# A change to a kernel

A Trainium2 kernel in raw Bass. Each change is traced through the code before it is run; then its result is given, and at the end why.

## The inputs

From the reference program:

~~~python
D_MODEL = 1024
BATCH = 1
SEQ = 1024
DEPTH = 2
DEC_BATCH = 8
DEC_SEQ = 4
PAST_LEN = 2048
PAGE_SIZE = 128
N_A_LAYERS = DEPTH // 2
N_B_LAYERS = DEPTH - N_A_LAYERS
GLA_HEADS = 4
GLA_DK = D_MODEL // (2 * GLA_HEADS)
GLA_DV = D_MODEL // GLA_HEADS
GLA_QK = GLA_HEADS * GLA_DK
GLA_VD = GLA_HEADS * GLA_DV
GLA_GATE_RANK = 16
GLA_GATE_TAU = 16.0
GLA_CHUNK = 64
GLA_SPLITS = (GLA_QK, 2 * GLA_QK, 2 * GLA_QK + GLA_VD, 2 * GLA_QK + 2 * GLA_VD)
GLA_IN = 2 * GLA_QK + 2 * GLA_VD + GLA_GATE_RANK
ATT_HEAD_DIM = 64
ATT_HEADS = D_MODEL // ATT_HEAD_DIM
ATT_KV_HEADS = max(1, ATT_HEADS // 8)
ATT_GROUP = ATT_HEADS // ATT_KV_HEADS
D_ATT = ATT_HEADS * ATT_HEAD_DIM
KV_W = ATT_KV_HEADS * ATT_HEAD_DIM
WINDOW = 128
WIN_BUF = min(WINDOW, PAST_LEN)
N_BUCKETS = 32
MAX_DISTANCE = 128
D_FF = 2816
CONV_W = 3
EPS = 1e-6
kernel_name = 'yoco_gla_swa_sink_convffn_step'
_drawn_inputs = setup_inputs
def setup_inputs(seed: int = 0) -> dict:
    key = jax.random.key(seed)
    keys = list(jax.random.split(key, 32))
    def nrm(shape, scale):
        return scale * jax.random.normal(keys.pop(), shape, jnp.float32)
    def gain(shape):
        return 1.0 + 0.05 * jax.random.normal(keys.pop(), shape, jnp.float32)
    out = {}
    out['x_prompt'] = nrm((BATCH, SEQ, D_MODEL), 1.0)
    out['x_sample'] = nrm((DEC_BATCH, DEC_SEQ, D_MODEL), 1.0)
    out['state_gla'] = nrm((N_A_LAYERS, DEC_BATCH, GLA_HEADS, GLA_DK, GLA_DV), 0.5)
    out['cache_conv'] = nrm((DEPTH, DEC_BATCH, CONV_W - 1, D_FF), 1.0)
    out['cache_k_win'] = nrm((DEC_BATCH, WIN_BUF, ATT_KV_HEADS, ATT_HEAD_DIM), 1.0)
    out['cache_v_win'] = nrm((DEC_BATCH, WIN_BUF, ATT_KV_HEADS, ATT_HEAD_DIM), 1.0)
    out['g_mix_pre'] = gain((DEPTH, D_MODEL))
    out['g_mix_post'] = gain((DEPTH, D_MODEL))
    out['g_ffn_pre'] = gain((DEPTH, D_MODEL))
    out['g_ffn_post'] = gain((DEPTH, D_MODEL))
    out['w_in_a'] = nrm((N_A_LAYERS, D_MODEL, GLA_IN), D_MODEL ** -0.5)
    out['w_gate_up'] = nrm((N_A_LAYERS, GLA_GATE_RANK, GLA_QK), GLA_GATE_RANK ** -0.5)
    out['b_gate'] = nrm((N_A_LAYERS, GLA_QK), 0.1)
    out['g_gla_out'] = gain((N_A_LAYERS, GLA_DV))
    out['w_out_a'] = nrm((N_A_LAYERS, GLA_VD, D_MODEL), GLA_VD ** -0.5)
    out['g_kv'] = gain((D_MODEL,))
    out['w_kv'] = nrm((D_MODEL, 2 * KV_W), D_MODEL ** -0.5)
    out['rel_bias'] = nrm((N_BUCKETS, ATT_HEADS), 0.5)
    out['w_q_b'] = nrm((N_B_LAYERS, D_MODEL, D_ATT), D_MODEL ** -0.5)
    out['sinks'] = nrm((N_B_LAYERS, ATT_HEADS), 0.5)
    out['w_o_b'] = nrm((N_B_LAYERS, D_ATT, D_MODEL), D_ATT ** -0.5)
    out['w_up'] = nrm((DEPTH, D_MODEL, 2 * D_FF), D_MODEL ** -0.5)
    out['conv_w'] = nrm((DEPTH, CONV_W, D_FF), CONV_W ** -0.5)
    out['conv_b'] = nrm((DEPTH, D_FF), 0.02)
    out['w_down'] = nrm((DEPTH, D_FF, D_MODEL), D_FF ** -0.5)
    return out
def setup_inputs(seed=0):
    import zlib
    import numpy as np
    out = dict(_drawn_inputs(seed))
    spreads = {}
    factors = {'sinks': 8.0, 'conv_b': 3.24}
    for name, (base, spread) in spreads.items():
        noise = np.random.default_rng([zlib.crc32(name.encode()), seed]).standard_normal(out[name].shape)
        drawn = base * np.exp(spread * noise) if base else spread * noise
        out[name] = __import__('jax').numpy.asarray(drawn.astype(out[name].dtype))
    for name, factor in factors.items():
        out[name] = (out[name] * factor).astype(out[name].dtype)
    return out
~~~

## The kernel

This version passes the check below. Parts that the changes do not touch are left out, as marked.

~~~python
import math
from contextlib import ExitStack
import numpy as np
import concourse.bass as bass
from concourse import mybir
fp32 = mybir.dt.float32
fp32r = mybir.dt.float32r
bf16 = mybir.dt.bfloat16
ALU = mybir.AluOpType
ACT = mybir.ActivationFunctionType
AX = mybir.AxisListType
P = 128
D = 1024
KT = D // P
SEQ, NB, LS = 1024, 8, 4
SAMP = NB * LS
T = SEQ + SAMP
# ... lines 18 to 20 left out
CH = 128
NCHUNK = SEQ // CH
TAU = 16.0
LEVELS = (64, 32, 16, 8)
FINE = 8
GATE_FLOOR = -20.0 * TAU
HD, NQ, NKV = 64, 16, 2
WIN = 128
# ... lines 29 to 33 left out
UW = UP + NB * (2 + LS)
# ... lines 35 to 51 left out
HP = 512
HB = HP // WIN
HUW = 2 + HP + NB * (2 + LS)
# ... lines 55 to 137 left out
def build(nc, wall, xT, gains, ffnpar, wgate, state, kcT, vc, ck, cv, onehot, masks, smask, bmask,
# ... lines 139 to 146 left out
    with ctx:
# ... lines 148 to 183 left out
        KD = place("gkd", [P, HB, P], offset=KD_AT)
# ... lines 185 to 193 left out
        QT, KTl = (QT0, QT1), (KT0, KT1)
# ... lines 195 to 199 left out
        V = place("gv", [P, HB + 1, DV])
# ... lines 201 to 208 left out
        S = place("gstate", [P, H, DV])
        KDS = place("gkd_s", [P, P])
        SB = place("gstates", [P, NB, DV])
        MLEV = place("mlev", [P, 5, CH], bf16)
        SCM = place("scan_masks", [P, 2, WM], bf16)
        SMASK = place("smask_t", [SAMP, SAMP], bf16)
        BMASK = place("bmask_t", [P, 2])
        QSP = place("gq_spread", [P, NB * (SAMP + LS)])
        VREP = place("gv_four_times", [P, 2, P])
        XS = place("go_by_token", [P, DV])
        SEL = place("select", [P, SAMP])
# ... lines 220 to 226 left out
        SS = place("scores", [P, 2, 2, NBW])
# ... lines 228 to 235 left out
        QS = place("q_sample", [P, 4, SAMP])
# ... lines 237 to 239 left out
        BM4 = place("s_mask", [P, NB])
        SM4 = place("s_mask_new", [P, SAMP])
        SKS = place("s_sinks", [P, NKV * 2])
        KV_AT = at[0]
        KCG = place("kcg", [P, NB, WIN])
        VCG = place("vcg", [P, NB, HD])
        SX = place("s_scores", [P, T])
        PX = place("s_probs_t", [P, NB, P])
        PXN = place("s_probs_new_t", [SAMP, P])
# ... lines 249 to 263 left out
        PS = ctx.enter_context(nc.psum_tensor("banks", [P, 8, 512], fp32))
# ... lines 265 to 278 left out
        dn_full, dn_add = sem("down_full"), sem("down_added")
# ... lines 280 to 286 left out
        lv_d, lv_e, lv_qk, lv_pe, lv_m, lv_a = (sem(f"level_{x}") for x in ("diff", "exp", "qk", "scores", "masked", "added"))
# ... lines 288 to 305 left out
        sn, sk, sf, sa, es, rc, sc = (sem("att_" + x) for x in ("sinks_negated", "sink", "scores", "biased", "exp", "rden", "scaled"))
        tf, te, of, xh, xl = (sem("att_" + x) for x in ("pt", "pt_copied", "o", "hi", "lo"))
        xsn, xsf, xsa, xsb, xex, xrc, xsc, xtf, xte, xof, xoh, xol = (
            sem("samp_" + x) for x in ("scores_new", "scores", "biased", "masked", "exp", "rden", "scaled", "pt", "pt_copied", "o", "hi", "lo"))
# ... lines 310 to 364 left out
        def project(pe, X, b, c, bank, full, ks=range(KT)):
# ... lines 366 to 400 left out
        def part(m):
            return slice(m * KH, (m + 1) * KH)
# ... lines 403 to 435 left out
        def pair(y):
            return slice(2 * y, 2 * y + 2)
# ... lines 438 to 521 left out
        LV = (4, 0, 1, 2, 3)
# ... lines 523 to 525 left out
        DVE_GLA = ({("states", 0): ("F0",), ("sums", 0): ("F1",), ("states", 1): ("n0a", "n0b"), ("sums", 1): ("l0a",),
                    ("scores", 2): ("l0b",), ("states", 2): ("n1a", "n1b"), ("sums", 2): ("l1a",), ("start", 3): ("l1b",)},
                   {("states", 0): ("f0",), ("sums", 0): ("f1",), ("states", 1): ("s0", "s1", "a0", "a1"),
                    ("sums", 1): ("s2", "s3", "a2", "a3"), ("states", 2): ("F0",), ("sums", 2): ("F1",),
                    ("scores", 3): ("n0a", "n0b"), ("states", 3): ("l0a", "l0b", "n1a", "n1b"), ("squares", 3): ("l1a", "l1b")})
# ... lines 531 to 535 left out
        def four_times(x):
            return x.unsqueeze(1).broadcast_to([P, 4, SAMP])
        def levels_of(buf, L):
            v = buf[:, 0:HP].rearrange("p (n s) -> p n s", s=2 * L)
            return v[:, :, 0:L], v[:, :, L:2 * L], v[:, :, L - 1:L]
        def pe_gla(pe):
# ... lines 542 to 557 left out
            def key(u, ks):
                X = u // H
                pe.wait_ge(w_lo, BLK["k", u] + 1)
                for c in range(len(CHUNKS[X])):
                    if X and ks is not SECOND:
                        pe.wait_ge(qk_ev, QK["q", u, c])
                    project(pe, X, BLK["k", u], c, (5, 4 + c)[X], qk_full, ks)
            def value(u, t, ks):
                X = u // H
                pe.wait_ge(w_lo, BLK["v", u, t] + 1)
                for c in range(len(CHUNKS[X])):
                    project(pe, X, BLK["v", u, t], c, 2 * t + c, v_full_, ks)
            pe.wait_ge(glr_one, 1)
            query(0, ALL)
            gates(0)
            key(0, ALL)
            value(0, 0, ALL)
            value(0, 1, ALL)
            def turn(u):
                X, h = divmod(u, H)
                more = u + 1 < TURNS
                def outgate(t, ks):
                    pe.wait_ge(w_lo, BLK["r", u, t] + 1)
                    for c in range(len(CHUNKS[X])):
                        if t and X:
                            pe.wait_ge(r_ev, VR[u, 0, c])
                        project(pe, X, BLK["r", u, t], c, 4 + (c if X else t), r_full, ks)
                def level(s):
                    pe.wait_ge(lv_qk, 5 * u + s + 1)
                    if s >= 2:
                        pe.wait_ge(lv_m, 5 * u + s - 1)
                    elif u:
# ... lines 590 to 596 stand in the diff
                        last = nc.tensor.matmul(PS[0:SAMP, 3, 0:SAMP], KTl[0][:, x], QT[0][:, x], start=True, stop=True)
                    last.then_inc(lv_pe, 1)
                def by_token():
                    pe.wait_ge(v_ev_, VR[u, 1, len(CHUNKS[X]) - 1])
                    if u in SUMS_AT:
                        pe.wait_ge(ms_done, NORMS[SUMS_AT[u]])
                    for i in range(HB):
                        for d in range(2):
                            last = nc.tensor.transpose(PS[:, i // 2, (i % 2) * DV + d * P:(i % 2) * DV + (d + 1) * P],
                                                       O[:, d, i * CH:(i + 1) * CH], ident[:])
                    if X:
                        for d in range(2):
                            last = nc.tensor.transpose(PS[:, 2, d * P:(d + 1) * P], VREP[:, d], ident[:])
                    last.then_inc(vt_full, 1)
                def keys_by_token():
                    pe.wait_ge(in_k, u + 1)
                    pe.wait_ge(lv_m, 5 * u + 4)
                    for c in range(HB):
                        last = nc.tensor.transpose(PS[:, 7, c * CH:(c + 1) * CH], KTl[1][:, c * CH:(c + 1) * CH], ident[:])
                    if X:
                        last = nc.tensor.transpose(PS[:, 3, P:2 * P], KREP[:], ident[:])
                    last.then_inc(kd_full, 1)
                def state_deltas():
                    pe.wait_ge(kd_ev, u + 1)
                    pe.wait_ge(vt_ev, u + 1)
                    for c in range(HB):
                        nc.tensor.matmul(PS[:, c // 2, (c % 2) * DV:(c % 2 + 1) * DV], KD[:, c], V[:, c],
                                         start=True, stop=True).then_inc(ds_full, 1)
                def outputs(c):
                    x = slice(c * CH, (c + 1) * CH)
                    if c == 0:
                        pe.wait_ge(lv_a, 4 * u + 4)
# ... lines 629 to 632 left out
                    for d in range(2):
                        out = PS[:, 2 + c // 2, 2 * d * CH + (c % 2) * CH:2 * d * CH + (c % 2 + 1) * CH]
                        last = nc.tensor.matmul(out, V[:, c, d * P:(d + 1) * P], AT[:, x], start=True, stop=not inter)
                        if inter:
                            before = S[:, h, d * P:(d + 1) * P] if c == 0 else SV[:, c - 1, d * P:(d + 1) * P]
                            last = nc.tensor.matmul(out, before, QT[1][:, x], start=False, stop=True)
                    last.then_inc(o_full, 1)
                def sample_outputs():
                    pe.wait_ge(s_upd, 4 * u + 4)
                    pe.wait_ge(si_in, 16 * h + 16)
                    for b in range(NB):
                        j = 32 * (b % 4)
                        nc.tensor.matmul(PS[j:j + SAMP, 0, 0:DV], QSP[:, b * SAMP:(b + 1) * SAMP], SB[:, b],
                                         start=(b < 4), stop=(4 < b), skip_group_check=True)
                    nc.tensor.matmul(PS[0:SAMP, 0, 0:DV], AT[0:SAMP, HP:HP + SAMP], V[0:SAMP, HB, :],
                                     start=False, stop=True, skip_group_check=True).then_inc(xs_full, 1)
                def sample_outputs_by_feature():
                    pe.wait_ge(xs_ev, h + 1)
                    for d in range(2):
                        last = nc.tensor.matmul(PS[:, d, 0:SAMP], XS[:, d * P:(d + 1) * P], SEL[:], start=True, stop=True)
                    last.then_inc(os_full, 1)
                def sample_deltas(first, end):
# ... lines 655 to 657 left out
                    for b in range(first, end):
                        if b >= 2:
                            pe.wait_ge(ss_upd, 8 * h + b - 1)
                        j = SAMP * (b % 4)
                        nc.tensor.matmul(PS[:, 6 + b % 2, 0:DV], KDM[j:j + SAMP, b // 4], V[j:j + SAMP, HB, :],
# ... lines 663 to 747 left out
        def dve_gla(dve):
# ... lines 749 to 768 left out
            def distance(u, s):
                X, n = u // H, LV[s]
# ... lines 771 to 778 left out
                        last = nc.vector.tensor_tensor(o, f, f[:, :, 1:2].broadcast_to(list(f.shape)), ALU.subtract)
                    last.then_inc(lv_d, 1)
                    return
                dve.wait_ge(lv_qk, 5 * u + s)
                left, right, ref = levels_of(Z, LEVELS[n])
                tl, tr, _ = levels_of(T1, LEVELS[n])
                shape = list(left.shape)
                nc.vector.tensor_tensor(tl, ref.broadcast_to(shape), left, ALU.subtract)
                nc.vector.tensor_tensor(tr, right, ref.broadcast_to(shape), ALU.subtract).then_inc(lv_d, 1)
            def decayed(u, s):
                X, n = u // H, LV[s]
                dve.wait_ge(lv_e, 5 * u + s + 1)
                if s == 0:
                    x = slice(0, WX[X])
                    nc.vector.tensor_tensor(QT[0][:, x], Q[:, x], QT[0][:, x], ALU.mult)
                    nc.vector.tensor_tensor(KTl[0][:, x], K[:, x], KTl[0][:, x], ALU.mult).then_inc(lv_qk, 1)
                    return
                L = LEVELS[n]
                tl, tr, _ = levels_of(T1, L)
                nc.vector.tensor_tensor(levels_of(QT[s % 2], L)[1], levels_of(Q, L)[1], tr, ALU.mult)
                nc.vector.tensor_tensor(levels_of(KTl[s % 2], L)[0], levels_of(K, L)[0], tl, ALU.mult).then_inc(lv_qk, 1)
            def masked(u, s):
                X, n = u // H, LV[s]
                dve.wait_ge(lv_pe, 5 * u + s + 1)
                if s == 0:
                    if X:
                        nc.vector.tensor_tensor(AT[0:SAMP, HP:WM], PS[0:SAMP, 3, 0:SAMP], SMASK[:], ALU.mult)
                    nc.vector.tensor_tensor(AT[:, 0:HP].rearrange("p (c i) -> p c i", i=CH),
                                            PS[:, 6].rearrange("p (c i) -> p c i", i=CH),
                                            MLEV[:, n:n + 1].broadcast_to([P, HB, CH]), ALU.mult).then_inc(lv_m, 1)
                    return
                if s > 2:
                    dve.wait_ge(lv_a, 4 * u + s - 2)
# ... lines 812 to 818 stand in the diff
                L = LEVELS[LV[s]]
                a = levels_of(AT, L)[1]
                dve.wait_ge(lv_m, 5 * u + s + 1)
                if s > 1:
                    dve.wait_ge(lv_a, 4 * u + s - 1)
                nc.vector.tensor_tensor(a, a, TM[:, s % 2].rearrange("p (n s) -> p n s", s=L), ALU.add).then_inc(lv_a, 1)
            dve.wait_ge(m0c_in, 16 * 11)
            rest_after(dve, ("glr", 0))
            rest_after(dve, ("q", 0))
            minus_abs(0)
            log_sigmoid(0)
            running_sums(0)
            distance(0, 0)
            dve.wait_ge(qk_ev, QK["k", 0, 0])
            rest_after(dve, ("k", 0))
            decayed(0, 0)
            distance(0, 1)
            for t in range(2):
                rest_after(dve, ("v", 0, t))
            def turn(u):
                X, h = divmod(u, H)
                more = u + 1 < TURNS
                W = WX[X]
                if u:
                    dve.wait_ge(dn_full, dn_end(("gla", u - 1)))
                    for t in range(2):
                        rest_after(dve, ("o", u - 1, t))
                for step in gla_steps(DVE_GLA, u, "start"):
                    dve_step(dve, *step)
                def samples(first, end):
                    for b in range(first, end):
# ... lines 850 to 856 stand in the diff
                masked(u, 0)
                decayed(u, 2)
                distance(u, 3)
                masked(u, 1)
                decayed(u, 3)
                added(u, 1)
                rest_after(dve, ("r", u, 0))
                distance(u, 4)
                masked(u, 2)
                decayed(u, 4)
                added(u, 2)
                dve.wait_ge(lv_qk, 5 * u + 5)
                f = Z[:, 0:HP].rearrange("p (n s) -> p n s", s=CH)
                o = T1[:, 0:HP].rearrange("p (n s) -> p n s", s=CH)
                last = nc.vector.tensor_tensor(o, f[:, :, CH - 1:CH].broadcast_to(list(f.shape)), f, ALU.subtract)
                if X:
                    f = Z[:, HP:WM].rearrange("p (n s) -> p n s", s=LS)
                    o = T1[:, HP:WM].rearrange("p (n s) -> p n s", s=LS)
                    last = nc.vector.tensor_tensor(o, f[:, :, LS - 1:LS].broadcast_to(list(f.shape)), f, ALU.subtract)
                last.then_inc(in_d, 1)
                masked(u, 3)
                added(u, 3)
                rest_after(dve, ("r", u, 1))
                dve.wait_ge(in_e, u + 1)
                if X:
                    nc.vector.tensor_tensor(KREP[:].rearrange("p (j s) -> p j s", j=4), four_times(K[:, HP:WM]),
                                            four_times(T1[:, HP:WM]), ALU.mult)
                nc.vector.tensor_tensor(KTl[1][:, 0:HP], K[:, 0:HP], T1[:, 0:HP], ALU.mult).then_inc(in_k, 1)
                if X:
                    dve.wait_ge(qs_zero, 1)
                    if h:
                        dve.wait_ge(xs_full, h)
                    nc.vector.tensor_tensor(QSP[:].rearrange("p (b s) -> p b s", b=NB)[:, :, 0:LS],
                                            Q[:, HP:WM].rearrange("p (b s) -> p b s", b=NB),
                                            QT[1][:, HP:WM].rearrange("p (b s) -> p b s", b=NB), ALU.mult)
                nc.vector.tensor_tensor(QT[1][:, 0:HP], Q[:, 0:HP], QT[1][:, 0:HP], ALU.mult).then_inc(in_q, 1)
# ... lines 893 to 896 left out
                for step in gla_steps(DVE_GLA, u, "scores"):
# ... lines 898 to 902 left out
                for c in range(HB):
# ... lines 904 to 908 left out
                    if c == HB - 1:
# ... lines 910 to 913 left out
                    after = SV[:, c] if c < HB - 1 else S[:, h]
# ... lines 915 to 931 left out
                if X:
                    samples(4, NB)
# ... lines 934 to 966 left out
        def act_gla(act):
# ... lines 968 to 1000 left out
            def level(u, s):
# ... lines 1002 to 1004 left out
                else:
                    x = slice(0, WX[u // H])
                    if u:
                        act.wait_ge(o_full, 4 * u)
                    nc.scalar.activation(QT[0][:, x], T1[:, x], ACT.Exp, scale=1.0 / TAU)
                    nc.scalar.activation(KTl[0][:, x], T1[:, x], ACT.Exp, scale=-1.0 / TAU).then_inc(lv_e, 1)
            def values(u, t):
                if u:
                    act.wait_ge(gq_l, u)
                for c, (o, w_) in enumerate(CHUNKS[u // H]):
                    act.wait_ge(v_full_, VR[u, t, c])
                    last = nc.scalar.activation(O[:, t, o:o + w_], PS[:, 2 * t + c, 0:w_], ACT.Copy)
                    if o + w_ > HP:
                        last = nc.scalar.activation(VREP[:, t].rearrange("p (j s) -> p j s", j=4),
                                                    four_times(PS[:, 2 * t + c, w_ - SAMP:w_]), ACT.Copy)
                    last.then_inc(v_ev_, 1)
# ... lines 1021 to 1029 left out
            for t in range(2):
                values(0, t)
                values_done(0, t)
            level(0, 1)
            def turn(u):
# ... lines 1035 to 1057 left out
                if X:
                    last = nc.scalar.activation(V[:, HB], PS[:, 2, 0:DV], ACT.Copy)
# ... lines 1060 to 1066 left out
                nc.scalar.activation(EL[:, 0:HB], Z[:, CH - 1:HP:CH], ACT.Exp, scale=1.0 / TAU)
                if X:
                    nc.scalar.activation(EL[:, 8:16], Z[:, HP + LS - 1:WM:LS], ACT.Exp, scale=1.0 / TAU)
                nc.scalar.activation(QT[1][:, 0:W], Z[:, 0:W], ACT.Exp, scale=1.0 / TAU).then_inc(in_e, 1)
# ... lines 1071 to 1085 left out
                def kept(i):
                    act.wait_ge(o_full, 4 * u + 2 * i + 2)
                    nc.scalar.activation(O[:, :, 2 * i * CH:2 * (i + 1) * CH],
# ... lines 1089 to 1097 left out
                if X:
                    act.wait_ge(os_full, h + 1)
                    nc.scalar.activation(O[:, :, HP:WM], PS[:, 0:2, 0:SAMP], ACT.Copy).then_inc(os_ev, 1)
# ... lines 1101 to 1128 left out
                if more:
                    level(u + 1, 0)
                    values(u + 1, 0)
                    values(u + 1, 1)
# ... lines 1133 to 1167 left out
        def pe_ffn_tile(pe, f, t):
# ... lines 1169 to 1188 left out
            if f == 1 and t == KV_TILE + 2:
                pe.wait_ge(kv_ev, KVF[0, 1, 0])
                pe.wait_ge(dn_add, dn_end((f, t // 2 - 1)))
                for i in range(HB):
# ... lines 1193 to 1313 left out
        def act_ffn(act, l):
# ... lines 1315 to 1347 left out
            for f, t in ffn_tiles(l):
# ... lines 1349 to 1369 left out
                if f == 1 and t == KV_TILE + 2:
                    act.wait_ge(kt_full, 1)
                    nc.scalar.activation(VTOK[:, 0:HB].rearrange("p a n -> p (a n)"), PS[:, 6], ACT.Copy).then_inc(kt_ev, 1)
# ... lines 1373 to 1394 left out
        NIT, PAIRS, WINDOWS = 16 * HB, 16, 8
        def it_of(g):
            q, i = divmod(g, HB)
            X = q // 8
            return X, q, i, HB * X + i, (WIN if g % (8 * HB) % HB == 0 and X == 0 else 0)
# ... lines 1400 to 1417 left out
        def pass_at(s):
            return (2, 1) if s < NIT // 2 else (3, 0)
        def pe_att(pe):
# ... lines 1421 to 1437 left out
                        if q >= 11 and q % 2 and c == 0:
                            pe.wait_ge(xsa, 3 * (k - 5) + 3)
                    project(pe, X, BLK["aq", X, p], c, 5 + c if q else 0, q_full, ks)
            def scores(g):
                X, q, i, blk, x0 = it_of(g)
                if i == 0:
                    pe.wait_ge(q_ev, AQ[X, q % 8, len(CHUNKS[X]) - 1])
                    if g in (0, NIT // 2):
                        pe.wait_ge(kg_in[X], 16 * 2 * NKV)
                if g:
                    pe.wait_ge(sa, g)
                for e in range(2):
                    x = slice(64 * e, 64 * e + 64)
                    last = nc.tensor.matmul(PS[:, e, x0:2 * WIN], Q1[x, q % 2, i * WIN:(i + 1) * WIN],
                                            KG[x, q % 8 // 4, (blk - 1) * WIN + x0:(blk + 1) * WIN], start=True, stop=True)
                last.then_inc(sf, 1)
            def transposed(g):
                X, q, i, blk, x0 = it_of(g)
                pe.wait_ge(sc, g + 1)
                if g:
                    pe.wait_ge(te, g)
                for e in range(2):
                    for k in range(x0 // WIN, 2):
                        m = 2 * e + k
                        last = nc.tensor.transpose(PS[:, 2, m * P:(m + 1) * P], EX[:, g % 3, e, k * WIN:(k + 1) * WIN],
                                                   ident[:])
                last.then_inc(tf, 1)
            def values(g):
                X, q, i, blk, x0 = it_of(g)
                pe.wait_ge(te, g + 1)
                if g >= 2 and g % 2 == 0:
                    pe.wait_ge(xl, g // 2)
# ... lines 1470 to 1477 stand in the diff
            def downs(k, units):
                _, X, d = group(k)
                for t in range(2):
                    pe.wait_ge(w_lo, BLK["ao", X, d, t] + 1)
                if units[0] == 0:
                    pe.wait_ge(xl, 4 * k + 4)
                    if X:
                        pe.wait_ge(xol, d + 1)
                    if k == 0:
                        pe.wait_ge(ms_done, NORMS[2, "kv", 1])
                    elif k == 1:
                        pe.wait_ge(kv_ev, KVF[1, 1, 1])
                    else:
                        pe.wait_ge(q_ev, AQ[1, min(2 * k - 4, 7), 1])
                    if k in (4, 6):
                        pe.wait_ge(ms_done, NORMS[3, "post" if k == 4 else "pre", 0])
                for m in units:
                    down_unit(pe, X, group(k), m, [BLK["ao", X, d, t] for t in range(2)],
                              [OH1[:, (2 * k + t) % 3] for t in range(2)], [OL1[:, (2 * k + t) % 3] for t in range(2)],
                              down_bank(k, m), 3)
            def keys_values(x, ks):
                pe.wait_ge(al_done, 2 * ACTS[2, "kv", 1] - (ks is FIRST))
                pe.wait_ge(w_lo, BLK["kv", 1, x] + 1)
                pe.wait_ge(dn_add, dn_end(group(0)))
                for c in range(2):
                    if x:
                        pe.wait_ge(kv_ev, KVF[1, 0, c])
                    project(pe, 1, BLK["kv", 1, x], c, 6 + c, kv_full, ks)
            def by_token(r):
                pe.wait_ge(kv_ev, KVF[1, 1, 1])
                pe.wait_ge(q_ev, AQ[0, 6, 0])
                pe.wait_ge(kt_ev, 1 + r)
                tiles = [(VTT, i) for i in range(HB)] if r == 0 else [(VTT, HB), (KTT, HB - 1), (KTT, HB)]
                for x, (src, i) in enumerate(tiles):
                    n = P if i < HB else SAMP
                    last = nc.tensor.transpose(PS[0:n, 5, x * P:(x + 1) * P], src[:, i * P:i * P + n], ident[:])
                last.then_inc(kt_full, 1)
            def s_query(d, e):
                return QS[64 * e:64 * e + 64, 2 * d % 4:2 * d % 4 + 2].rearrange("p t m -> p (t m)")
            def s_scores(d, half):
                if half:
                    pe.wait_ge(xsa, 3 * d + 2)
                else:
                    pe.wait_ge(kc_in, 32 * (d // 2) + 32)
                    pe.wait_ge(q_ev, AQ[1, min(2 * d + 2, 7), 1])
                for e in range(2):
                    x = slice(64 * e, 64 * e + 64)
                    last = nc.tensor.matmul(PS[x, 5, :], s_query(d, e),
                                            KCG[x, 4 * half:4 * half + 4].rearrange("p b k -> p (b k)"), start=True, stop=True)
                last.then_inc(xsf, 1)
            def s_new(d):
                pe.wait_ge(qs_ev, 2 * d + 2)
                for e in range(2):
                    x = slice(64 * e, 64 * e + 64)
                    last = nc.tensor.matmul(PS[x, 4, 2 * WIN:2 * WIN + SAMP], s_query(d, e), KG[x, d // 2, SEQ:T],
                                            start=True, stop=True)
                last.then_inc(xsn, 1)
            def s_transposed(d, r):
                pe.wait_ge(xsc, d + 1)
                if r:
                    pe.wait_ge(xte, 3 * d + r)
                elif d:
                    pe.wait_ge(dn_add, dn_end(group(d + 3)))
                else:
                    pe.wait_ge(dn_add, dn_end(group(3)))
                for b in range(4 * r, 4 * r + 4) if r < 2 else ():
                    last = nc.tensor.transpose(PS[:, 7, b % 4 * P:(b % 4 + 1) * P], SX[:, b * WIN:(b + 1) * WIN], ident[:])
                if r == 2:
                    last = nc.tensor.transpose(PS[0:SAMP, 7, 0:P], SX[:, SEQ:T], ident[:])
                last.then_inc(xtf, 1)
# ... lines 1548 to 1557 stand in the diff
            query(0, ALL)
            pe_ffn_downs(pe, 1, FG - 1)
            pe.wait_ge(kt_ev, 1)
            for s in range(NIT + 4):
                k, w = divmod(s, 8)
                d = k - 4
                if s < NIT:
# ... lines 1565 to 1570 stand in the diff
                    if w in FIRST_QUERIES:
                        query(*FIRST_QUERIES[w])
                elif w < 2 and k < 8:
                    query(2 * k + 1, (FIRST, SECOND)[w])
                elif w < 4 and k < 7:
                    if k == 3 and w == 2:
                        pe.wait_ge(al_done, 2 * ACTS[2, "mix", 1])
                    query(2 * k + 2, (FIRST, SECOND)[w - 2])
                if s in KV_AT:
                    keys_values(*KV_AT[s])
                if w >= 4 and 1 <= k < 8:
                    units = len(down_units((k - 1) // 4)) // 4
# ... lines 1583 to 1590 stand in the diff
                    if w in (4, 5) and d < 4:
                        s_scores(d, w - 4)
                    if w < 3 and d:
                        s_transposed(d - 1, w)
                    if w == 3 and d:
                        s_values(d - 1)
                if s in PE_AT:
                    if SUM_BANK[s] == 3:
                        pe.wait_ge(dn_add, dn_end(group(k - 2)))
                    pe_step(pe, *pass_at(s), PE_AT[s], SUM_BANK[s])
                if s == NIT:
                    pe.wait_ge(sa, NIT)
                elif s == NIT + 2:
                    pe.wait_ge(te, NIT)
                if s >= NIT:
                    pe_first_block(pe, 2, "u" if w < 2 else "val", (FIRST, SECOND)[w % 2])
            downs(7, range(len(down_units(1))))
        def dve_att(dve):
            rest_after(dve, ("aq", 0, 0))
            dve_ffn_adds(dve, 1, FG - 1)
            for t in range(2):
                rest_after(dve, ("d", 1, FG - 1, t))
            dve.wait_ge(a_c_in, 16 * 3)
            dve.wait_ge(sn, 1)
            nc.vector.tensor_scalar(SKS[:], SKS[:], -1.0, None, ALU.mult).then_inc(sn, 1)
            dve.wait_ge(sn, 2)
            def biased(g):
                X, q, i, blk, x0 = it_of(g)
                u, r = g % 2, g % 8
                if i < 2:
                    if g >= 2:
                        dve.wait_ge(es, g - 1)
# ... lines 1623 to 1629 left out
                for e in range(2):
                    last = nc.vector.tensor_tensor_reduce(SS[:, u, e, x0:2 * WIN], PS[:, e, x0:2 * WIN], BI[:, q % 2, e, x0:], -1.0,
# ... lines 1632 to 1637 left out
            def lo(g):
                X, q, i, blk, x0 = it_of(g)
                x = slice((i - 1) * WIN, (i + 1) * WIN)
# ... lines 1641 to 1649 left out
            def s_new(d):
                dve.wait_ge(xsn, d + 1)
                dve.wait_ge(sb_in[d % 2], 64 * (d // 2) + 64)
                if d:
                    dve.wait_ge(xtf, 3 * d)
                nc.vector.tensor_tensor(SX[:, SEQ:T].rearrange("p (b k) -> p b k", b=NB),
                                        PS[:, 4, 2 * WIN:2 * WIN + SAMP].rearrange("p (b k) -> p b k", b=NB),
                                        SBC[:, d % 2, WIN:WIN + LS].unsqueeze(1).broadcast_to([P, NB, LS]), ALU.add).then_inc(xsa, 1)
            def s_add(d, half):
                dve.wait_ge(xsf, 2 * d + half + 1)
                nc.vector.tensor_tensor(SX[:, 512 * half:512 * half + 512].rearrange("p (b k) -> p b k", b=4),
                                        PS[:, 5].rearrange("p (b k) -> p b k", b=4),
                                        SBC[:, d % 2, 0:WIN].unsqueeze(1).broadcast_to([P, 4, WIN]), ALU.add).then_inc(xsa, 1)
            def s_masked(d):
                dve.wait_ge(xsa, 3 * d + 3)
                nc.vector.tensor_tensor_reduce(SX[:, 0:SEQ].rearrange("p (b k) -> p b k", b=NB),
                                               SX[:, 0:SEQ].rearrange("p (b k) -> p b k", b=NB), bc(BM4[:], WIN), -1.0,
                                               SKS[:, d:d + 1], ALU.add, ALU.min, SST[:, 0:1]).then_inc(xsb, 1)
                dve.wait_ge(xsb, 2 * d + 1)
                nc.vector.tensor_tensor_reduce(SX[:, SEQ:T], SX[:, SEQ:T], SM4[:], -1.0, SST[:, 0:1], ALU.add, ALU.min,
                                               SST[:, 1:2]).then_inc(xsb, 1)
            def s_scaled(d):
                dve.wait_ge(xex, d + 1)
                nc.vector.tensor_tensor(SST[:, 4:5], SST[:, 4:5], SST[:, 5:6], ALU.add).then_inc(xrc, 1)
                dve.wait_ge(xrc, 2 * d + 1)
                nc.vector.reciprocal(SST[:, 6:7], SST[:, 4:5]).then_inc(xrc, 1)
                dve.wait_ge(xrc, 2 * d + 2)
                nc.vector.tensor_scalar(SX[:], SX[:], SST[:, 6:7], None, ALU.mult).then_inc(xsc, 1)
            def s_lo(d):
                dve.wait_ge(xoh, d + 1)
                for t in range(2):
                    slot = (2 * (d + 4) + t) % 3
                    last = nc.vector.tensor_tensor(OL1[:, slot, HP:WM], PS[:, 7, SAMP * t:SAMP * t + SAMP],
                                                   OH1[:, slot, HP:WM].bitcast(fp32), ALU.subtract)
                last.then_inc(xol, 1)
            for s in range(NIT + 4):
                k, w = divmod(s, 8)
                d = k - 4
                if 1 <= s <= NIT:
                    divided(s - 1)
                if s >= 4 and s % 2 == 1:
                    lo(s - 4)
                if s < NIT:
                    biased(s)
                for q in range(1, PAIRS):
                    if QUERY_DONE[q] + 1 == s:
                        rest_after(dve, ("aq", q // 8, q % 8))
                if s in (19, 20):
                    rest_after(dve, ("kv", 1, s - 19))
                if w < 2 and k >= 2:
                    rest_after(dve, ("ao", (k - 2) // 4, (k - 2) % 4, w))
                if w >= 4 and 1 <= k < 8:
                    units = len(down_units((k - 1) // 4)) // 4
                    adds(k - 1, range((w - 4) * units, (w - 3) * units))
                if d >= 0:
                    if w == 3 and d:
                        s_lo(d - 1)
                    elif w == 5:
                        s_new(d)
                        s_add(d, 0)
                    elif w == 6:
                        s_add(d, 1)
                        s_masked(d)
                    elif w == 7 and d < 4:
                        s_scaled(d)
                if s in DVE_AT:
                    for name in DVE_AT[s]:
                        dve_step(dve, *pass_at(s), name)
                if s in (18, 22):
                    for z in range(2):
                        dve_norm(dve, 2, "mix", 1, (s - 18) // 4, z)
                if s in (21, 24):
                    for z in range(2):
                        dve_lo(dve, 2, "mix", 1, (s - 21) // 3, z)
            rest_after(dve, ("u", 2, 0))
            rest_after(dve, ("val", 2, 0))
            adds(7, range(len(down_units(1))))
            for t in range(2):
                rest_after(dve, ("ao", 1, 3, t))
        def act_att(act):
            def query(q):
                X, p = divmod(q, 8)
                if q >= 2:
                    act.wait_ge(sf, HB * (q - 1))
                for c, (o, w_) in enumerate(CHUNKS[X]):
                    act.wait_ge(q_full, AQ[X, p, c])
                    if X and c:
                        if p >= 4:
                            act.wait_ge(xsf, 2 * ((p - 4) // 2) + 2)
                        nc.scalar.activation(QS[:, p % 4], PS[:, 5 + c, w_ - SAMP:w_], ACT.Copy, scale=HD ** -0.5).then_inc(qs_ev, 1)
                    nc.scalar.activation(Q1[:, q % 2, o:o + w_], PS[:, 5 + c if q else 0, 0:w_], ACT.Copy, scale=HD ** -0.5).then_inc(q_ev, 1)
                round_after(act, ("aq", X, p))
            def bias(q):
                act.wait_ge(sa, HB * (q - 1))
                for e in range(2):
                    act.dma_start(BI[:, q % 2, e], bias_of(q, e)).then_inc(bi_in[q % 2], 16)
            def exps(g):
                X, q, i, blk, x0 = it_of(g)
# ... lines 1748 to 1752 left out
                for e in range(2):
                    last = nc.scalar.activation(EX[:, g % 3, e, x0:], SS[:, u, e, x0:], ACT.Exp, bias=ST[:, r, 2 + e:3 + e],
                                                scale=-1.0, accum_out=ST[:, r, 4 + e:5 + e])
                last.then_inc(es, 1)
            def scaled(g):
                X, q, i, blk, x0 = it_of(g)
                act.wait_ge(rc, g + 1)
                for e in range(2):
                    x = EX[:, g % 3, e, x0:2 * WIN]
                    last = nc.scalar.activation(x, x, ACT.Copy, scale=ST[:, g % 8, 6 + e:7 + e])
                last.then_inc(sc, 1)
            def turned(g):
                X, q, i, blk, x0 = it_of(g)
# ... lines 1766 to 1769 left out
                if x0:
# ... lines 1771 to 1774 left out
            def hi(g):
                X, q, i, blk, x0 = it_of(g)
                x = slice((i - 1) * WIN, (i + 1) * WIN)
# ... lines 1778 to 1789 left out
            def by_token(r):
                act.wait_ge(kt_full, 2 + r)
                if r == 0:
                    nc.scalar.activation(VTOK[:, HB:2 * HB].rearrange("p a n -> p (a n)"), PS[:, 5], ACT.Copy).then_inc(kt_ev, 1)
                else:
                    nc.scalar.activation(VTOK[0:SAMP, 8], PS[0:SAMP, 5, 0:P], ACT.Copy)
                    nc.scalar.activation(KTOK[:, 0], PS[:, 5, P:2 * P], ACT.Copy)
                    nc.scalar.activation(KTOK[0:SAMP, 1], PS[0:SAMP, 5, 2 * P:3 * P], ACT.Copy).then_inc(kt_ev, 1)
# ... lines 1798 to 1801 left out
            def s_turned(d, r):
# ... lines 1803 to 1805 left out
                if r < 2:
                    nc.scalar.activation(PX[:, 4 * r:4 * r + 4].rearrange("p b n -> p (b n)"), PS[:, 7], ACT.Copy).then_inc(xte, 1)
                else:
                    nc.scalar.activation(PXN[:], PS[0:SAMP, 7, 0:P], ACT.Copy).then_inc(xte, 1)
            def s_hi(d):
                act.wait_ge(xof, d + 1)
                act.wait_ge(dn_full, dn_end(group(d + 3)))
                for t in range(2):
                    last = nc.scalar.activation(OH1[:, (2 * (d + 4) + t) % 3, HP:WM], PS[:, 7, SAMP * t:SAMP * t + SAMP], ACT.Copy)
# ... lines 1815 to 1823 left out
            for s in range(NIT + 4):
# ... lines 1825 to 1828 left out
                if 1 <= s <= NIT:
                    scaled(s - 1)
                if s < NIT:
                    exps(s)
                if 2 <= s < NIT + 2:
# ... lines 1834 to 1850 left out
                if s % HB == 0 and HB <= s < NIT - HB:
                    bias(s // HB + 1)
# ... lines 1853 to 1863 left out
        def sp_sample_bias(sp, d):
            if d >= 2:
                sp.wait_ge(xsa, 3 * (d - 2) + 3)
            for t in range(2):
                for e in range(2):
                    y = 64 * e + 32 * t
                    sp.dma_start(SBC[y:y + 32, d % 2], bass.AP(r_dram.tensor, (4 * d + 2 * t + e) * (P * RL) + (WIN - 1),
                                                               [[0, NB], [RL - 1, LS], [1, WIN + LS]])).then_inc(sb_in[d % 2], 16)
# ... lines 1872 to 1877 left out
        def sp_windows(sp):
# ... lines 1879 to 1881 left out
            for dst, tile, old in ((vwin_s, VTOK[0:SAMP, 8], cv), (kwin_s, KTOK[0:SAMP, 1], ck)):
                for b in range(NB):
# ... lines 1884 to 1890 left out
        def sp_value_cache(sp, n):
            if n:
                sp.wait_ge(xof, 2 * n)
            sp.dma_start(VCG[:], vc[:, :, 64 * n:64 * n + 64]).then_inc(vc_in, 16)
# ... lines 1895 to 1935 left out
        def _(sp):
# ... lines 1937 to 1948 left out
            for j in range(4):
                x = slice(j * SAMP, (j + 1) * SAMP)
                sp.dma_start(BMASK[x], bmask[:, j:NB:4], allow_slow_non_contiguous=True).then_inc(m0c_in, 16)
                sp.dma_start(SEL[x], ident_in[0:SAMP, 0:SAMP]).then_inc(m0c_in, 16)
# ... lines 1953 to 2145 left out
def _constants():
# ... lines 2147 to 2158 left out
    j, i = np.arange(CH)[:, None], np.arange(CH)[None, :]
    masks = np.zeros((CH, 5, CH), np.float32)
    for n, L in enumerate(LEVELS):
        masks[:, n] = (j // (2 * L) == i // (2 * L)) & (j % (2 * L) < L) & (i % (2 * L) >= L)
    masks[:, 4] = (j // FINE == i // FINE) & (j <= i)
    j, i = np.arange(SAMP)[:, None], np.arange(SAMP)[None, :]
    same = (j // LS == i // LS)
    smask = (same & (j <= i)).astype(np.float32)
    bmask = (np.arange(SAMP)[:, None] // LS == np.arange(NB)[None, :]).astype(np.float32)
    scan = np.ones((2, T), np.float32)
    scan[0, 0:SEQ:CH] = 0
# ... lines 2170 to 2180 left out
def _lay_out(i):
# ... lines 2182 to 2211 left out
    x = np.concatenate([i["x_prompt"][0], i["x_sample"].reshape(SAMP, D)], 0)
# ... lines 2213 to 2222 left out
    out = dict(wall=wall, xT=xT, gains=np.concatenate(rows, 0).T, ffnpar=par, wgate=wg,
               state=i["state_gla"][0].transpose(1, 2, 0, 3),
               kcT=i["cache_k_win"].transpose(2, 3, 0, 1).reshape(P, NB, WIN),
               vc=i["cache_v_win"].transpose(1, 0, 2, 3).reshape(WIN, NB, P),
               ck=i["cache_k_win"].reshape(NB, WIN, P), cv=i["cache_v_win"].reshape(NB, WIN, P),
               table=i["rel_bias"], sinks=sinks, **_constants())
    return {k: np.ascontiguousarray(v) for k, v in out.items()}
_OUTS = dict(yT=(NC, P, KT, CW), gla_p=(H, DK, DV), gla_s=(H, DK, NB, DV), conv_new=(2, P, FT, 18),
             kwin_p=(WIN, P), kwin_s=(NB, WIN, P), vwin_p=(WIN, P), vwin_s=(NB, WIN, P))
def kernel(**inputs):
# ... lines 2233 to 2245 left out
    return (c(y[0:SEQ].reshape(1, SEQ, D)), c(y[SEQ:].reshape(NB, LS, D)),
            c(np.asarray(r["gla_p"]).reshape(1, 1, H, DK, DV)), c(np.asarray(r["gla_s"]).transpose(2, 0, 1, 3).reshape(1, NB, H, DK, DV)),
            c(conv[:, 0:2].reshape(2, 1, 2, FF)), c(conv[:, 2:18].reshape(2, NB, 2, FF)),
            c(np.asarray(r["kwin_p"]).reshape(1, WIN, *window)), c(np.asarray(r["kwin_s"]).reshape(NB, WIN, *window)),
            c(np.asarray(r["vwin_p"]).reshape(1, WIN, *window)), c(np.asarray(r["vwin_s"]).reshape(NB, WIN, *window)))
~~~

## The check

Each version is built for the chip and then run in the instruction-level simulator with its race detector on. The run must end, and the outputs must be finite and agree with the reference within bounds. A version can fail by a data race, a semaphore race, a deadlock, NaN or inf, wrong values, a read of memory that it has not written, or a refusal by the build. The simulator fills memory that was never written with NaN and refuses most reads of bytes that still belong to an earlier tile.

## Change 1, to the kernel above

~~~diff
--- before.py
+++ after.py
@@ -590,7 +590,12 @@
                         pe.wait_ge(dn_add, dn_end(("gla", u - 1)))
                     for c in range(HB):
                         x = slice(c * CH, (c + 1) * CH)
-                        last = nc.tensor.matmul(PS[:, 6 + s % 2, x], KTl[s % 2][:, x], QT[s % 2][:, x], start=True, stop=True)
+                        out, queries = PS[:, 6 + s % 2, x], QT[s % 2][:, x]
+                        if s:
+                            L = LEVELS[LV[s]]
+                            out = PS[:, 6 + s % 2, c * (CH // 2):(c + 1) * (CH // 2)].rearrange("p (n s) -> p n s", s=L)
+                            queries = queries.rearrange("p (n s) -> p n s", s=2 * L)[:, :, L:2 * L]
+                        last = nc.tensor.matmul(out, KTl[s % 2][:, x], queries, start=True, stop=True)
                     if s == 0 and X:
                         pe.wait_ge(v_ev_, VR[u, 1, 1])
                         x = slice(HP, HP + SAMP)
@@ -812,7 +817,7 @@
                 L = LEVELS[n]
                 nb = CH // (2 * L)
                 mask = MLEV[:, n].rearrange("p (n s) -> p n s", s=2 * L)[:, :, L:2 * L].unsqueeze(1).broadcast_to([P, HB, nb, L])
-                scores = PS[:, 6 + s % 2].rearrange("p (c n s) -> p c n s", c=HB, s=2 * L)[:, :, :, L:2 * L]
+                scores = PS[:, 6 + s % 2, 0:HP // 2].rearrange("p (c n s) -> p c n s", c=HB, s=L)
                 nc.vector.tensor_tensor(TM[:, s % 2].rearrange("p (c n s) -> p c n s", c=HB, s=L), scores, mask,
                                         ALU.mult).then_inc(lv_m, 1)
             def added(u, s):
@@ -850,7 +855,6 @@
                         dve.wait_ge(ss_full, 8 * h + b + 1)
                         nc.vector.scalar_tensor_tensor(SB[:, b], SB[:, b], EL[:, 8 + b:9 + b], PS[:, 6 + b % 2, 0:DV],
                                                        ALU.mult, ALU.add).then_inc(ss_upd, 1)
-                nc.vector.memset(levels_of(QT[1], LEVELS[0])[0], 0.0)
                 nc.vector.memset(levels_of(KTl[1], LEVELS[0])[1], 0.0)
                 decayed(u, 1)
                 distance(u, 2)
@@ -1470,8 +1474,8 @@
                     if X and g % 8 == 2:
                         pe.wait_ge(xsa, 3 * (g // 8 - 4) + 1)
                 o, n = WIN * (g % 2), HD * (q % 8 // 4)
-                for e in range(2):
-                    for k in range(x0 // WIN, 2):
+                for k in range(x0 // WIN, 2):
+                    for e in range(2):
                         last = nc.tensor.matmul(PS[64 * e:64 * e + 64, 4, o:o + WIN], VTOK[:, blk - 1 + k, n:n + HD],
                                                 PT[:, g % 2, 2 * e + k], start=(k == x0 // WIN), stop=(k == 1))
                 last.then_inc(of, 1)
@@ -1548,10 +1552,12 @@
             def s_values(d):
                 pe.wait_ge(xte, 3 * d + 3)
                 pe.wait_ge(vc_in, 16 * (d // 2) + 16)
+                for b in range(NB):
+                    for e in range(2):
+                        y = slice(64 * e, 64 * e + 64)
+                        nc.tensor.matmul(PS[y, 7, 0:2 * SAMP], VCG[:, b], PX[:, b, y], start=(b == 0), stop=False)
                 for e in range(2):
                     y = slice(64 * e, 64 * e + 64)
-                    for b in range(NB):
-                        nc.tensor.matmul(PS[y, 7, 0:2 * SAMP], VCG[:, b], PX[:, b, y], start=(b == 0), stop=False)
                     last = nc.tensor.matmul(PS[y, 7, 0:2 * SAMP], VTOK[0:SAMP, 8, HD * (d // 2):HD * (d // 2) + HD], PXN[:, y],
                                             start=False, stop=True)
                 last.then_inc(xof, 1)
@@ -1565,6 +1571,8 @@
                     scores(s)
                 if s == 0:
                     pe.wait_ge(dn_add, dn_end((1, FG - 1)))
+                if 3 <= s < NIT + 3:
+                    values(s - 3)
                 if 2 <= s < NIT + 2:
                     transposed(s - 2)
                 if k == 0:
@@ -1583,8 +1591,6 @@
                     downs(k - 1, range((w - 4) * units, (w - 3) * units))
                 if d >= 0 and w == 4 and d < 4:
                     s_new(d)
-                if 3 <= s < NIT + 3:
-                    values(s - 3)
                 if s in (21, 22):
                     by_token(s - 21)
                 if d >= 0:
~~~

### Trace

1. The hunks, in the diff's order.
   - (a) `level`: for s>0 each chunk writes 64 packed columns of bank 6+s%2 and reads only the right halves of `QT[s%2]`.
   - (b) `masked`: reads columns 0:256 of that bank in packed form.
   - (c) `turn` of `dve_gla`: the memset of the left halves of `QT[1]` goes; the one on `KTl[1]` stays.
   - (d) `values(g)` of `pe_att`: loops swapped to k outer, e inner; bank 4.
   - (e) `s_values(d)`: loops swapped to b outer, e inner; bank 7.
   - (f) The PE loop: `values(s - 3)` moves up to before `transposed(s - 2)`.
   - (g) The old place of that call, after `downs` and `s_new`, is removed.

2. Hunk (a), shapes. `LV = (4, 0, 1, 2, 3)`, so s=1 has L=64, s=2 L=32, s=3 L=16, s=4 L=8.
   - At s=1, chunk 0: out is columns 0:64 as [P,1,64]; queries are columns 64:128 as [P,1,64].
   - At s=4, chunk 3: out is columns 192:256 as [P,8,8]; queries are [P,8,8] from columns 384:512.
   - The counts agree, and the output stays in one bank. Every matmul is a complete group, so the clearing of bits by the next start harms nothing.

3. Hunk (b). Does `masked` read the same packing? `0:HP // 2` is 256 columns, split as c=4, n=64/L, s=L, which is column 64c+Ln+s. This is exactly where (a) put it. The mask is [P,4,nb,L] with nb=128/(2L)=64/L, the same shape. At s=0 both sides still use the full bank 6. This closes.

4. Hunk (c). Does anything still read the left halves of `QT[1]` before they are written?
   - At s=1 the matmul reads right halves of L=64, which `decayed(u, 1)` writes through `levels_of(QT[s % 2], L)[1]`.
   - At s=3 it reads right halves of L=16, all written by `decayed(u, 3)`.
   - The later full read, in `outputs`, follows ACT's `activation(QT[1][:, 0:W], ...)`, which fills every column.
   - Keys still enter whole: `KTl[1]` has its right halves zeroed and left halves written at s=1, and finite leftovers at s=3, whose rows the mask zeroes. `KTl[0]` is written whole at s=0.
   - No unwritten byte is reached.

5. Hunk (d). Do the two interleaved groups erase each other? e=0 writes partitions 0–63 and e=1 writes 64–127 of bank 4. The Trainium skill's PSUM page says that a `first_mm` clears the bank only on the 32-partition quadrants it writes, and that groups in different quadrants are independent. At k=0 both start, at k=1 both add; with x0=128 only k=1 runs, as start and stop. The sums hold. `last` is still e=1, k=1, and matmuls complete in program order by the TensorE page, so `of` stays sound.

6. Hunk (e). Same partitions and bank rule, bank 7: b=0 starts for both e, b=1..7 add, and the `PXN` matmuls stop each. `PX[:, b, y]` and `VCG[:, b]` are unchanged. `sample_outputs` carries `skip_group_check=True` around a similar interleaving, whereas (d) and (e) do not. What that check counts is not printed, so no verdict rests on it.

7. Hunks (f) and (g): the waits in the moved call. For g=s-3, `values` waits `te` ≥ s-2; `transposed(s-2)` right after waits `te` ≥ s-2 as well, so that wait adds nothing. For even g ≥ 2 there is also `xl` ≥ g//2, and, nested there, `if X and g % 8 == 2:` with `xsa` ≥ 3*(g//8 - 4)+1. NIT = 16*4 = 64, and X is 1 from g=32. First trips: s=3, g=0 has only the `te` wait. s=5, g=2 adds `xl` ≥ 1, while X=0 skips `xsa`.

8. The `xl` wait. At s=5 DVE's `lo(1)` is the first `xl`, and it needs ACT's `hi(1)`, which needs `of` from `values(1)`, issued at PE step 4. Is `hi(1)` queued behind `turned(3)`, which needs `transposed(3)`, now issued after `values(2)`? The part of ACT's loop that places `hi` is left out, so this one stays open.

9. The `xsa` wait, at the first trip that has it: g=34, s=37, k=4, w=5, d=0. PE must see `xsa` ≥ 1. The only first increment is in DVE's `s_new(0)`, which runs `elif w == 5`, in DVE's own step 37. Its partner `xsn` comes from PE's `s_new(0)` at step 36 (w=4), so that part is available.

10. What does DVE run before `s_new(0)` in step 37? In printed order: `divided(36)`, `lo(33)`, `biased(37)`, then, because `w >= 4 and 1 <= k < 8`, `adds(3, range(units, 2 * units))`, and only then the `if d >= 0` block holding `s_new(0)`. `biased(37)` needs `scores(37)`, which PE issues before the moved call, so that passes.

11. Who feeds `adds(3, range(units, 2 * units))`? PE's `downs(3, range(units, 2 * units))`, under the same `w >= 4` branch at s=37. At s=36 PE issued only `range(0, units)`. In the old loop PE reached `downs` before `values(34)`, so DVE could finish the adds, run `s_new(0)` and raise `xsa`. In the new loop `values(34)` stands before `downs` on the one PE stream, and its `pe.wait_ge(xsa, 1)` holds back everything after it.

12. Does `adds` really wait for those units? Its body is left out. It is the consumer of the partial sums that `down_unit` leaves in a PSUM bank; elsewhere the printed code pairs `dn_full` (PE) with `dn_add` (DVE). Adding units PE has not computed would be a race and wrong in the passing code, so the wait must exist. `units` is a quarter of the unit list, and the four slices w=4..7 are the only places that issue `downs(3)`, so the slice is not empty.

13. The cycle is then: PE at `values(34)` waits for `xsa` 1; `xsa` 1 needs DVE's `s_new(0)`; that stands behind `adds(3, second quarter)`; that needs `downs(3, second quarter)`; that stands behind `values(34)` on PE. No other instruction raises `xsa` to 1, since `s_add(0, 0)` and `s_add(0, 1)` come after `s_new(0)`. The cycle does not depend on timing.

14. Weighing. The packed scores, the dropped memset and the interleaved quadrants hold on the printed lines. The moved `values` call closes a PE–DVE wait cycle at step 37 on every schedule, or already at step 5 if `hi` sits behind `turned`. Both give the same outcome. The remaining doubt is the unprinted group check, which could refuse the kernel earlier, and the unprinted body of `adds`. The forecast is a deadlock.

Verdict before the run: it deadlocks (chance of passing: 4 in 100).

### Result

The version failed with a data race.

~~~text
PsumBankConflict: PSUM bank conflict (core 0): Activation READ(banks) and the earlier PE WRITE(banks) both use PSUM bank 4, partitions 0-31, and nothing orders them: the earlier instruction is PE instruction #8637 and engine Activation is only synchronized with PE instructions through #8624.
Prior Instruction I-20540 :  PE Matmult wait:S[q_sample_copied]>=2 out=[dt.float32@banks_set+2304:[[4096, 64], [1, 32]]] in=[dt.float32@kg_115_set+1024:[[2112, 64], [1, 32]], dt.float32@q_sample_117_set:[[128, 64], [1, 64]]] start_tensor_calc=True stop_tensor_calc=True tile_size=(64, 64) tile_position=(0, 0) 
Current Instruction I-9033 : ACT Activation wait:S[down_full]>=384 out=[dt.float32r@o_hi_113_set+1088:[[1632, 128], [1, 256]]] in=[dt.float32@banks_set+2048:[[4096, 128], [1, 256]], 0, 1, 0] func=ActivationFunctionType.Copy  update:S[att_hi]++1
~~~

## Trying a fix

The PE write is `s_new(0)`, on `xsn`'s side of step 36: it fills columns 256:288 of bank 4 after waiting `q_sample_copied` for 2. The Activation reads columns 0:256 and raises `att_hi`; its output offset 1088 is slot 2, column 0, so it is `hi(33)`. It likely waits only for `values(33)`'s `of`. Hunks (f) and (g) put `values(33)` before `s_new(0)`, so `of` no longer covers that write: PE is known through #8624, the write is #8637. The repair must issue `s_new` before `values` again. Then `values(34)` at step 37 still waits `xsa` 1, which DVE raises behind `adds(3, ...)`, whose `downs` now follow `values(34)`. DVE's `s_new` must therefore precede `adds`, yet stay after `lo(33)`. Both moves keep the early `values`.

~~~diff
--- before.py
+++ after.py
@@ -1572,4 +1572,6 @@
                 if s == 0:
                     pe.wait_ge(dn_add, dn_end((1, FG - 1)))
+                if d >= 0 and w == 4 and d < 4:
+                    s_new(d)
                 if 3 <= s < NIT + 3:
                     values(s - 3)
@@ -1590,6 +1592,4 @@
                     units = len(down_units((k - 1) // 4)) // 4
                     downs(k - 1, range((w - 4) * units, (w - 3) * units))
-                if d >= 0 and w == 4 and d < 4:
-                    s_new(d)
                 if s in (21, 22):
                     by_token(s - 21)
@@ -1705,4 +1705,6 @@
                 if w < 2 and k >= 2:
                     rest_after(dve, ("ao", (k - 2) // 4, (k - 2) % 4, w))
+                if w == 5 and d >= 0:
+                    s_new(d)
                 if w >= 4 and 1 <= k < 8:
                     units = len(down_units((k - 1) // 4)) // 4
@@ -1712,5 +1714,4 @@
                         s_lo(d - 1)
                     elif w == 5:
-                        s_new(d)
                         s_add(d, 0)
                     elif w == 6:
~~~

With `s_new(0)` ahead of `values(33)`, the `of` increment again covers both writes of bank 4. At step 37 DVE can raise `xsa` after `lo(33)` and `biased(37)`, both fed before PE's `values(34)`, so the wait cycle opens. The order of `xsa` increments is unchanged. The risk lies in left-out ACT lines: a sample copy standing before `hi` could wait for PE work that now follows `values`. Steps before 36 already ran, which favours a pass. Chance of passing: 77 in 100.

The patched version passed the check.

The run confirms that the patched version passes; it was not run on a chip. The patch cures the bank 4 conflict and keeps every hunk. It adds no wait, but DVE's `adds` at w=5 now stand behind `s_new`'s waits on `xsn`, `sb_in` and, from d=1, `xtf`, and PE's `values` at w=4 now stands behind `s_new`'s wait on `qs_ev`. That DVE's read of bank 4 in `s_new(0)` follows PE's `values(33)` rests on the left-out waits of `lo(33)` and `hi(33)`. No run tested the DVE move alone, and the cycle it removes was inferred from the left-out body of `adds`. "It likely waits only for `values(33)`'s `of`" is false: the message shows `wait:S[down_full]>=384`.

## Why change 1 failed

The PSUM page of the Trainium skill and the message give the rule: two engines on one bank × quadrant need an order, even for disjoint columns. Before the change, in-order completion of matmuls let one increment cover both PE writes. On a chip, the same page says, a TensorE write that overlaps a ScalarE read raises `PSUM_COLLISION`, and readers mostly get wrong data.

The trace in hindsight. Step 7 went wrong: it followed only "the waits in the moved call" and never asked which bank 4 accesses the call had crossed. The printed `s_new` writes `PS[x, 4, 2 * WIN:2 * WIN + SAMP]` and `values` writes bank 4 too; the order of their calls is reversed at w=4. Step 9 met PE's `s_new(0)` only as a source of `xsn`.

The cycle of steps 10 to 13 lies at s=37, one step after the PE write of the conflict, and the conflict was reported first. It remains plausible but was never run: step 12 inferred the wait inside `adds`. The patched version lacks it, since DVE's `s_new(d)` now stands before `adds`, so `xsa` no longer depends on that slice of `downs`.

Step 14's forecast of a deadlock did not come true: the run reported a data race first. Its alternative, a deadlock at step 5, is false: the failing run got to s=36, and the patched version keeps `values` before `transposed`.

To carry over. When a call that raises a semaphore moves earlier on the PE stream, list the PSUM writes it passes: a reader released by that increment may have been ordered after them only through PE's in-order completion, and then needs another order if it shares a bank and quadrant with them. Compare by bank and quadrant, not by column.
